# A change to a kernel

A Trainium2 kernel in Tile. Each change is traced through the code before it is run; then its result is given, and at the end why.

## The inputs

From the reference program:

~~~python
D_MODEL = 1024
BATCH = 1
SEQ = 1024
DEPTH = 1
DEC_BATCH = 1
DEC_SEQ = 64
PAST_LEN = 512
CHUNK = 64
RET_HEADS = 4
RET_DK = 128
RET_DV = 128
GLA_HEADS = 4
GLA_DK = 64
GLA_DV = 128
GLA_RANK = 16
GLA_TAU = 16.0
D_FF = 2816
CONV_W = 3
ROPE_BASE = 10000.0
EPS = 1e-6
RET_W = RET_HEADS * RET_DV
GLA_W = GLA_HEADS * GLA_DV
MIX_W = RET_W + GLA_W
IN_WIDTHS = (RET_HEADS * RET_DK, RET_HEADS * RET_DK, RET_W, RET_W,
             GLA_HEADS * GLA_DK, GLA_HEADS * GLA_DK, GLA_W, GLA_W, GLA_RANK)
D_IN = sum(IN_WIDTHS)
kernel_name = "hybrid_retention_gla_convffn_stream_step"
_drawn_inputs = setup_inputs
def setup_inputs(seed: int = 0) -> dict:
    key = jax.random.key(seed)
    ks = jax.random.split(key, 24)
    n = jax.random.normal
    f = jnp.float32
    return {
        "x_prompt": n(ks[0], (BATCH, SEQ, D_MODEL), f),
        "x_sample": n(ks[1], (DEC_BATCH, DEC_SEQ, D_MODEL), f),
        "c_prompt": n(ks[2], (BATCH, D_MODEL), f),
        "c_sample": n(ks[3], (DEC_BATCH, D_MODEL), f),
        "state_ret": 0.5 * n(ks[4], (DEPTH, DEC_BATCH, RET_HEADS, RET_DK, RET_DV), f),
        "state_gla": 0.5 * n(ks[5], (DEPTH, DEC_BATCH, GLA_HEADS, GLA_DK, GLA_DV), f),
        "cache_ffn_conv": n(ks[6], (DEPTH, DEC_BATCH, CONV_W - 1, D_FF), f),
        "w_ada": 0.3 * D_MODEL ** -0.5 * n(ks[7], (DEPTH, D_MODEL, 6 * D_MODEL), f),
        "b_ada": 0.02 * n(ks[8], (DEPTH, 6 * D_MODEL), f),
        "g_norm_mix": 1.0 + 0.05 * n(ks[9], (DEPTH, D_MODEL), f),
        "w_in": D_MODEL ** -0.5 * n(ks[10], (DEPTH, D_MODEL, D_IN), f),
        "w_a2": GLA_RANK ** -0.5 * n(ks[11], (DEPTH, GLA_RANK, GLA_HEADS * GLA_DK), f),
        "b_a2": 0.1 * n(ks[12], (DEPTH, GLA_HEADS * GLA_DK), f),
        "g_ret_norm": 1.0 + 0.05 * n(ks[13], (DEPTH, RET_W), f),
        "g_gla_norm": 1.0 + 0.05 * n(ks[14], (DEPTH, GLA_W), f),
        "w_out": MIX_W ** -0.5 * n(ks[15], (DEPTH, MIX_W, D_MODEL), f),
        "g_norm_ffn": 1.0 + 0.05 * n(ks[16], (DEPTH, D_MODEL), f),
        "w_ffn_in": D_MODEL ** -0.5 * n(ks[17], (DEPTH, D_MODEL, 2 * D_FF), f),
        "conv_w": 0.5 * n(ks[18], (DEPTH, CONV_W, D_FF), f),
        "conv_b": 0.02 * n(ks[19], (DEPTH, D_FF), f),
        "w_ffn_out": D_FF ** -0.5 * n(ks[20], (DEPTH, D_FF, D_MODEL), f),
        "g_final": 1.0 + 0.05 * n(ks[21], (D_MODEL,), f),
    }
def setup_inputs(seed=0):
    import zlib
    import numpy as np
    out = dict(_drawn_inputs(seed))
    spreads = {}
    factors = {'state_gla': 5.733,
     'cache_ffn_conv': 5.81,
     'g_ret_norm': 8.0,
     'g_gla_norm': 8.0,
     'conv_b': 34.574}
    for name, (base, spread) in spreads.items():
        noise = np.random.default_rng([zlib.crc32(name.encode()), seed]).standard_normal(out[name].shape)
        drawn = base * np.exp(spread * noise) if base else spread * noise
        out[name] = __import__('jax').numpy.asarray(drawn.astype(out[name].dtype))
    for name, factor in factors.items():
        out[name] = (out[name] * factor).astype(out[name].dtype)
    return out
~~~

## The kernel

This version passes the check below. Parts that the changes do not touch are left out, as marked.

~~~python
from contextlib import ExitStack
import numpy as np
import concourse.bass as bass
import concourse.tile as tile
from concourse import mybir
from concourse.masks import make_identity
from concourse._compat import with_exitstack
F32 = mybir.dt.float32
F32R = mybir.dt.float32r
I32 = mybir.dt.int32
AF = mybir.ActivationFunctionType
ALU = mybir.AluOpType
PSUM = bass.MemoryType.PSUM
P = 128
D = 1024
KD = D // P
SEQ = 1024
SMP = 64
CW = 384
NC3 = 3
WID = (384, 384, 320)
FF = 2816
NF = FF // P
EPS = 1e-6
RH = 4
DK = 128
GTAU = 16.0
PAST = 512
ROPE_BASE = 10000.0
LEVELS = (64, 32, 16, 8, 4, 2, 1)
FGROUPS = (2,) * 11
C_RQ, C_RK, C_RV, C_RG, C_GQ, C_GK, C_GV, C_GR, C_GA = (
    0, 512, 1024, 1536, 2048, 2304, 2560, 3072, 3584)
LOG_G = [float(np.log1p(-(2.0 ** (-5.0 - h)))) for h in range(RH)]
@with_exitstack
def stream_step_kernel(
    ctx, tc,
    x_prompt, x_sample, c_prompt, c_sample, state_ret, state_gla, cache_ffn_conv,
    w_ada, b_ada, g_norm_mix, w_in, w_a2, b_a2, g_ret_norm, g_gla_norm, w_out,
    g_norm_ffn, w_ffn_in, conv_w, conv_b, w_ffn_out, g_final,
    t_cos, t_sin, t_dec, t_xi, t_zeta, t_mask,
    y_prompt, y_sample, o_ret_p, o_gla_p, o_cache_p, o_ret_s, o_gla_s, o_cache_s,
):
    nc = tc.nc
    V, S, G, T = nc.vector, nc.scalar, nc.gpsimd, nc.tensor
    const = ctx.enter_context(tc.tile_pool(name="const", bufs=1))
    wp = ctx.enter_context(tc.tile_pool(name="wp", bufs=3))
    actp = ctx.enter_context(tc.tile_pool(name="actp", bufs=48))
    small = ctx.enter_context(tc.tile_pool(name="small", bufs=4))
    mxg = ctx.enter_context(tc.tile_pool(name="mxg", bufs=12))
    ps_mm = ctx.enter_context(tc.tile_pool(name="ps_mm", bufs=3, space=PSUM))
    ps_sc = ctx.enter_context(tc.tile_pool(name="ps_sc", bufs=2, space=PSUM))
    ps_o = ctx.enter_context(tc.tile_pool(name="ps_o", bufs=2, space=PSUM))
    ps_st = ctx.enter_context(tc.tile_pool(name="ps_st", bufs=1, space=PSUM))
    def bank(pool=ps_mm, tag="mm"):
        return pool.tile([P, 512], F32, tag=tag, name=tag)
    ident = const.tile([P, P], F32, name="ident")
    make_identity(nc, ident)
    ones = const.tile([P, 1], F32, name="ones")
    G.memset(ones, 1.0)
    zeros = const.tile([P, 64], F32, name="zeros")
    G.memset(zeros, 0.0)
    def rows(ap):
        return ap.rearrange("(k p) -> k p", p=P)
    def wload(src, nk, ncol):
        raw = wp.tile([P, nk, ncol], F32, tag="raw", name="raw", bufs=3)
        nc.sync.dma_start(out=raw, in_=src.rearrange("(k p) c -> p k c", p=P))
        return raw
    def wsplit(raw, nk, ncol):
        hi = wp.tile([P, nk, ncol], F32R, tag="hi", name="hi", bufs=3)
        lo = wp.tile([P, nk, ncol], F32R, tag="lo", name="lo", bufs=3)
        S.copy(out=hi, in_=raw)
        V.tensor_tensor(out=lo, in0=raw, in1=hi.bitcast(F32), op=ALU.subtract)
        return hi, lo
    def weights(src, nk, ncol):
        return wsplit(wload(src, nk, ncol), nk, ncol)
    def mm3(out, trip):
        n = len(trip)
        for i, (sh, sl, mh, ml) in enumerate(trip):
            T.matmul(out, sh, mh, start=(i == 0), stop=False)
            T.matmul(out, sh, ml, start=False, stop=False)
            T.matmul(out, sl, mh, start=False, stop=(i == n - 1))
    def act_pair():
        return (actp.tile([P, CW], F32R, tag="act", name="act_hi"),
                actp.tile([P, CW], F32R, tag="act", name="act_lo"))
    def rsqrt(v, n, tag):
        ii = small.tile([P, n], I32, tag=tag + "i", name=tag + "i", bufs=2)
        V.tensor_scalar(out=ii, in0=v.bitcast(I32), scalar1=1, scalar2=None,
                        op0=ALU.logical_shift_right)
        jj = small.tile([P, n], I32, tag=tag + "j", name=tag + "j", bufs=2)
        V.tensor_scalar(out=jj, in0=ii, scalar1=-1, scalar2=0x5F3759DF,
                        op0=ALU.mult, op1=ALU.add)
        r = jj.bitcast(F32)
        for it in range(3):
            a = small.tile([P, n], F32, tag=f"{tag}a", name=tag + "a", bufs=2)
            V.scalar_tensor_tensor(out=a, in0=v, scalar=-0.5, in1=r, op0=ALU.mult, op1=ALU.mult)
            V.tensor_tensor(out=a, in0=a, in1=r, op=ALU.mult)
            r2 = small.tile([P, n], F32, tag=f"{tag}r", name=tag + "r", bufs=3)
            V.scalar_tensor_tensor(out=r2, in0=a, scalar=1.5, in1=r, op0=ALU.add, op1=ALU.mult)
            r = r2
        return r
    NV1 = 92
    v1r = const.tile([NV1, P], F32, name="v1r")
    off = {}
    at = 0
    for name, src, n in (("cp", c_prompt[0], 8), ("cs", c_sample[0], 8), ("bada", b_ada[0], 48),
                         ("gmix", g_norm_mix[0], 8), ("gret", g_ret_norm[0], 4),
                         ("ggla", g_gla_norm[0], 4), ("gffn", g_norm_ffn[0], 8),
                         ("ba2", b_a2[0], 2)):
        nc.scalar.dma_start(out=v1r[at:at + n, :], in_=rows(src))
        off[name] = at
        at += n
    NV1 = at
    v1 = const.tile([P, NV1], F32, name="v1")
    pv = bank(ps_st, "st")
    T.transpose(out=pv[:, 0:NV1], in_=v1r[0:NV1, :], identity=ident[0:NV1, 0:NV1])
    V.tensor_copy(out=v1, in_=pv[:, 0:NV1])
    def vec(name, i=0, n=1):
        return v1[:, off[name] + i:off[name] + i + n]
    csil = const.tile([P, KD, 2], F32, name="csil")
    S.activation(out=csil.rearrange("p k j -> p j k"),
                 in_=v1[:, off["cp"]:off["cp"] + 16].rearrange("p (j k) -> p j k", j=2),
                 func=AF.Silu)
    A1 = const.tile([P, KD, 2], F32, name="A1")
    B1 = const.tile([P, KD, 2], F32, name="B1")
    A2 = const.tile([P, KD, 2], F32, name="A2")
    B2 = const.tile([P, KD, 2], F32, name="B2")
    G1 = const.tile([P, KD, 2], F32, name="G1")
    G2 = const.tile([P, KD, 2], F32, name="G2")
    bp1 = const.tile([P, 48], F32, name="bp1")
    V.tensor_scalar(out=bp1, in0=vec("bada", 0, 48), scalar1=1.0, scalar2=None, op0=ALU.add)
    def mod_write(dst, k, which, psum):
        col = which * 8 + k
        if which in (1, 4):
            g = vec("gmix" if which == 1 else "gffn", k)
            V.tensor_scalar(out=dst[:, k, :], in0=psum, scalar1=bp1[:, col:col + 1], scalar2=g,
                            op0=ALU.add, op1=ALU.mult)
        else:
            V.tensor_scalar(out=dst[:, k, :], in0=psum, scalar1=vec("bada", col), scalar2=None,
                            op0=ALU.add)
    def load_x(c, k2):
        xt = wp.tile([P, 3, 256], F32, tag="raw", name="xt", bufs=3)
        cs = slice(k2 * 256, (k2 + 1) * 256)
        nb = 3 if c < 2 else 2
        nc.sync.dma_start(out=xt[:, 0:nb, :], in_=x_prompt[0, c * CW:c * CW + nb * P, cs]
                          .rearrange("(j p) d -> p j d", p=P))
        if c == 2:
            G.memset(xt[SMP:P, 2, :], 0.0)
            nc.sync.dma_start(out=xt[0:SMP, 2, :], in_=x_sample[0, :, cs])
        return xt
    attn_ctx = ExitStack()
    headp = attn_ctx.enter_context(tc.tile_pool(name="headp", bufs=1, reuse_waits="tile"))
    attn = None
    xs = {}
    def load_chunk(c):
        for t in range(c * 3, c * 3 + 3):
            xt = headp.tile([P, D], F32, tag="xs", name="xs", bufs=9)
            if t < 8:
                nc.sync.dma_start(out=xt, in_=x_prompt[0, t * P:(t + 1) * P, :])
            else:
                G.memset(xt[SMP:P, :], 0.0)
                nc.sync.dma_start(out=xt[0:SMP, :], in_=x_sample[0])
            xs[t] = xt
    def norm_chunk(c):
        ssq = small.tile([P, 3], F32, tag="ssq", name="ssq", bufs=3)
        for j in range(3):
            junk = wp.tile([P, D], F32, tag="lo", name="junk", bufs=3)
            S.activation(out=junk, in_=xs[c * 3 + j], func=AF.Square, accum_out=ssq[:, j:j + 1])
        vv = small.tile([P, 3], F32, tag="vv", name="vv", bufs=3)
        V.tensor_scalar(out=vv, in0=ssq, scalar1=1.0 / D, scalar2=EPS, op0=ALU.mult, op1=ALU.add)
        rstd = rsqrt(vv, 3, "n")
        for j in range(3):
            V.tensor_scalar(out=xs[c * 3 + j], in0=xs[c * 3 + j], scalar1=rstd[:, j:j + 1],
                            scalar2=None, op0=ALU.mult)
    def ada_load(which, q):
        c0 = which * D + q * 256
        out = []
        for k4 in range(2):
            wa = headp.tile([P, 4, 256], F32, tag="wa", name="wa", bufs=6)
            nc.sync.dma_start(out=wa, in_=w_ada[0, k4 * 512:(k4 + 1) * 512, c0:c0 + 256]
                              .rearrange("(k p) c -> p k c", p=P))
            out.append(wa)
        return out
    def mod_pe(which, dst, q):
        wa = ada_load(which, q)
        pm = bank(ps_st, "st")
        for i in range(2):
            for kk in range(KD):
                T.matmul(pm[:, 2 * i:2 * i + 2], wa[kk // 4][:, kk % 4, i * P:(i + 1) * P],
                         csil[:, kk, :], start=(kk == 0), stop=(kk == KD - 1))
        for i in range(2):
            mod_write(dst, q * 2 + i, which, pm[:, 2 * i:2 * i + 2])
    def mod_dve(which, dst, q, quick):
        wa = ada_load(which, q)
        accs = [headp.tile([P, 256], F32, tag=f"acc{j}", name=f"acc{j}", bufs=2)
                for j in range(2)]
        for kk in range(KD):
            for j in range(2):
                w = wa[kk // 4][:, kk % 4, :]
                if kk == 0:
                    V.tensor_scalar(out=accs[j], in0=w, scalar1=csil[:, kk, j:j + 1],
                                    scalar2=None, op0=ALU.mult)
                else:
                    V.scalar_tensor_tensor(out=accs[j], in0=w, scalar=csil[:, kk, j:j + 1],
                                           in1=accs[j], op0=ALU.mult, op1=ALU.add)
        pm = bank(ps_st, "st")
        if quick:
            for i in range(2):
                for j in range(2):
                    T.matmul(pm[:, 2 * i + j:2 * i + j + 1], accs[j][:, i * P:(i + 1) * P], ones,
                             start=True, stop=True)
            src = pm
        else:
            for i in range(2):
                for j in range(2):
                    n = 2 * i + j
                    T.transpose(out=pm[:, n * P:(n + 1) * P], in_=accs[j][:, i * P:(i + 1) * P],
                                identity=ident)
            src = small.tile([P, 4], F32, tag="msum", name="msum", bufs=2)
            V.tensor_reduce(out=src, in_=pm.rearrange("p (n q) -> p n q", q=P),
                            axis=mybir.AxisListType.X, op=ALU.add)
        for i in range(2):
            mod_write(dst, q * 2 + i, which, src[:, 2 * i:2 * i + 2])
    h = [[None] * KD for _ in range(NC3)]
    def make_h(c, k):
        pt = bank(ps_sc, "sc")
        for j in range(3):
            T.transpose(out=pt[:, j * P:(j + 1) * P], in_=xs[c * 3 + j][:, k * P:(k + 1) * P],
                        identity=ident)
        hf = headp.tile([P, CW], F32, tag="hf", name="hf", bufs=3)
        for lo_, hi_, j in (((0, CW, 0),) if c < 2 else ((0, 256, 0), (256, CW, 1))):
            V.tensor_scalar(out=hf[:, lo_:hi_], in0=pt[:, lo_:hi_], scalar1=A1[:, k, j:j + 1],
                            scalar2=B1[:, k, j:j + 1], op0=ALU.mult, op1=ALU.add)
        hh, hl = act_pair()
        S.copy(out=hh, in_=hf)
        G.tensor_tensor(out=hl, in0=hf, in1=hh.bitcast(F32), op=ALU.subtract)
        h[c][k] = (hh, hl)
    load_chunk(0)
    norm_chunk(0)
    for q in range(4):
        mod_dve(1, A1, q, True)
        mod_pe(0, B1, q)
        if q in (1, 2):
            load_chunk(q)
            norm_chunk(q)
        for k in (2 * q, 2 * q + 1):
            make_h(0, k)
    for c in (1, 2):
        for k in range(KD):
            make_h(c, k)
    def win(c0, ncol=P, k0=0, nk=KD):
        return weights(w_in[0, k0 * P:(k0 + nk) * P, c0:c0 + ncol], nk, ncol)
    def proj(c0, evac, src=None, acts=None):
        hi, lo = win(c0) if src is None else src
        for c in range(NC3):
            ps = bank()
            w = WID[c]
            a = (acts or h)[c]
            mm3(ps[:, 0:w], [(hi[:, k, :], lo[:, k, :], a[k][0][:, 0:w], a[k][1][:, 0:w])
                             for k in range(KD)])
            evac(c, w, ps)
    mix = [[None] * KD for _ in range(NC3)]
    def gate_evac(m):
        def f(c, w, ps):
            mt = mxg.tile([P, CW], F32, tag="mx", name="mix", bufs=12)
            S.activation(out=mt[:, 0:w], in_=ps[:, 0:w], func=AF.Silu)
            mix[c][m] = mt
        return f
    def late_gate(m):
        def f(c, w, ps):
            gt = attn.tile([P, CW], F32, tag="t1", name="gate", bufs=3)
            S.activation(out=gt[:, 0:w], in_=ps[:, 0:w], func=AF.Silu)
            mt = mix[c][m]
            V.tensor_tensor(out=mt[:, 0:w], in0=mt[:, 0:w], in1=gt[:, 0:w], op=ALU.mult)
        return f
    for m in range(4):
        proj(C_GR + m * P, gate_evac(4 + m))
    for which, dst in ((2, G1), (4, A2), (3, B2), (5, G2)):
        for q in range(4):
            mod_dve(which, dst, q, False)
    attn_ctx.close()
    attn_ctx = ExitStack()
    attn = attn_ctx.enter_context(tc.tile_pool(name="attn", bufs=3, reuse_waits="tile"))
    gla_ctx = ExitStack()
    glap = gla_ctx.enter_context(tc.tile_pool(name="glap", bufs=3, reuse_waits="tile"))
    tmask = glap.tile([P, 128 + 64 * len(LEVELS)], I32, name="tmask", bufs=1)
    wa2 = glap.tile([32, 256], F32, name="wa2", bufs=1)
    nc.scalar.dma_start(out=tmask, in_=t_mask)
    for r in range(2):
        nc.scalar.dma_start(out=wa2[16 * r:16 * r + 16, :], in_=w_a2[0])
    qbd = []
    for i in range(3):
        z = glap.tile([P, 3, 2, 64], F32, name=f"qbd{i}", bufs=1)
        G.memset(z, 0.0)
        qbd.append(z)
    sbd = []
    for i in range(3):
        z = glap.tile([P, 2, P], F32, name=f"sbd{i}", bufs=1)
        G.memset(z, 0.0)
        sbd.append(z)
    rga = wp.tile([P, KD, 16], F32, tag="rga", name="rga", bufs=1)
    nc.sync.dma_start(out=rga, in_=w_in[0, :, C_GA:C_GA + 16].rearrange("(k p) c -> p k c", p=P))
    wga = wp.tile([P, KD, 32], F32R, tag="wga", name="wga", bufs=1)
    wgb = wp.tile([P, KD, 32], F32R, tag="wgb", name="wgb", bufs=1)
    S.copy(out=wga[:, :, 0:16], in_=rga)
    V.tensor_tensor(out=wga[:, :, 16:32], in0=rga, in1=wga[:, :, 0:16].bitcast(F32),
                    op=ALU.subtract)
    S.copy(out=wgb[:, :, 0:16], in_=rga)
    S.copy(out=wgb[:, :, 16:32], in_=zeros[:, 0:1, None].broadcast_to([P, KD, 16]))
    ga = []
    for c in range(NC3):
        w = WID[c]
        ps = bank()
        for k in range(KD):
            T.matmul(ps[0:32, 0:w], wga[:, k, :], h[c][k][0][:, 0:w], start=(k == 0), stop=False)
            T.matmul(ps[0:32, 0:w], wgb[:, k, :], h[c][k][1][:, 0:w], start=False,
                     stop=(k == KD - 1))
        gt = glap.tile([32, CW], F32, tag="ga", name="ga", bufs=3)
        S.copy(out=gt[:, 0:w], in_=ps[0:32, 0:w])
        ga.append(gt)
    def vproj(c0):
        u = [win(c0, 256, 0, 4), win(c0, 256, 4, 4)]
        vt = []
        for c in range(NC3):
            v = attn.tile([P, 3, 256], F32, tag="v", name="v", bufs=3)
            for j in range(3):
                ps = bank()
                trip = []
                for k in range(KD):
                    hi, lo = u[k // 4]
                    a = h[c][k]
                    sl = slice(j * P, (j + 1) * P)
                    trip.append((a[0][:, sl], a[1][:, sl], hi[:, k % 4, :], lo[:, k % 4, :]))
                mm3(ps[:, 0:256], trip)
                S.copy(out=v[:, j, :], in_=ps[:, 0:256])
            vt.append(v)
        return vt
    def ragged(tag, pool=None):
        t = (pool or attn).tile([P, CW], F32, tag=tag, name=tag, bufs=3)
        return t
    def gla_pair(p):
        bt = []
        for c in range(NC3):
            w = WID[c]
            px = bank(ps_sc, "sc")
            T.matmul(px[:, 0:w], wa2[:, p * P:(p + 1) * P], ga[c][:, 0:w], start=True, stop=True)
            e = attn.tile([P, CW], F32, tag="t1", name="e", bufs=3)
            mn = attn.tile([P, CW], F32, tag="t2", name="mn", bufs=3)
            S.activation(out=e[:, 0:w], in_=px[:, 0:w], func=AF.Abs, bias=vec("ba2", p))
            V.tensor_scalar(out=mn[:, 0:w], in0=px[:, 0:w], scalar1=vec("ba2", p), scalar2=0.0,
                            op0=ALU.add, op1=ALU.min)
            S.activation(out=e[:, 0:w], in_=e[:, 0:w], func=AF.Exp, scale=-1.0)
            S.activation(out=e[:, 0:w], in_=e[:, 0:w], func=AF.Ln, bias=1.0)
            if w < CW:
                G.memset(mn[:, w:CW], 0.0)
            G.tensor_tensor(out=mn[:, 0:w], in0=mn[:, 0:w], in1=e[:, 0:w], op=ALU.subtract)
            b = glap.tile([P, CW], F32, tag="b", name="b", bufs=3)
            for j in range(3):
                sl = slice(j * P, (j + 1) * P)
                V.tensor_tensor_scan(out=b[:, sl], data0=ones.broadcast_to([P, P]),
                                     data1=mn[:, sl], initial=0.0, op0=ALU.mult, op1=ALU.add)
            bt.append(b)
        qt, kt = [], []
        def ev(lst, tag, scale):
            def f(c, w, ps):
                t = attn.tile([P, CW], F32, tag=tag, name=tag, bufs=3)
                if w < CW:
                    G.memset(t[:, w:CW], 0.0)
                if scale is None:
                    V.tensor_copy(out=t[:, 0:w], in_=ps[:, 0:w])
                else:
                    V.tensor_scalar(out=t[:, 0:w], in0=ps[:, 0:w], scalar1=scale, scalar2=None,
                                    op0=ALU.mult)
                lst.append(t)
            return f
        proj(C_GQ + p * P, ev(qt, "q", 0.125))
        proj(C_GK + p * P, ev(kt, "k", None))
        vt = vproj(C_GV + p * 256)
        sst = None
        for c in range(NC3):
            q, k, b, v = qt[c], kt[c], bt[c], vt[c]
            b3 = b.rearrange("p (j t) -> p j t", t=P)
            att = glap.tile([P, 3, 2, P], F32, tag="att", name="att", bufs=1)
            G.memset(att, 0.0)
            for hd in range(2):
                r = slice(hd * 64, hd * 64 + 64)
                pd = bank(ps_sc, "sc")
                for j in range(3):
                    T.matmul(pd[:, j * P:(j + 1) * P], k[r, j * P:(j + 1) * P],
                             q[r, j * P:(j + 1) * P], start=True, stop=True)
                V.copy_predicated(
                    out=att[:, :, hd, :],
                    mask=tmask[:, 0:P][:, None, :].broadcast_to([P, 3, P]),
                    data=pd[:, 0:CW].rearrange("p (j t) -> p j t", t=P))
            for li, cc in enumerate(LEVELS):
                nb = CW // (2 * cc)
                bv = b.rearrange("p (n t) -> p n t", t=2 * cc)
                dd = attn.tile([P, CW], F32, tag="t1", name="dd", bufs=3)
                dv = dd.rearrange("p (n t) -> p n t", t=2 * cc)
                G.tensor_tensor(out=dv, in0=bv,
                                in1=bv[:, :, cc - 1:cc].broadcast_to([P, nb, 2 * cc]),
                                op=ALU.subtract)
                S.activation(out=dv[:, :, 0:cc], in_=dv[:, :, 0:cc], func=AF.Exp,
                             scale=-1.0 / GTAU)
                S.activation(out=dv[:, :, cc:2 * cc], in_=dv[:, :, cc:2 * cc], func=AF.Exp,
                             scale=1.0 / GTAU)
                kk = attn.tile([P, CW], F32, tag="t2", name="kk", bufs=3)
                V.tensor_tensor(out=kk, in0=k, in1=dd, op=ALU.mult)
                z = qbd[li % 3]
                qv = q.rearrange("p (j n two t) -> p j n two t", j=3, two=2, t=cc)
                d5 = dd.rearrange("p (j n two t) -> p j n two t", j=3, two=2, t=cc)
                for hd in range(2):
                    r = slice(hd * 64, hd * 64 + 64)
                    zo = z[r, :, hd, :].rearrange("p j (n t) -> p j n t", t=cc)
                    V.tensor_tensor(out=zo, in0=qv[r, :, :, 1, :], in1=d5[r, :, :, 1, :],
                                    op=ALU.mult)
                pl = bank(ps_sc, "sc")
                for j in range(3):
                    T.matmul(pl[:, j * P:(j + 1) * P], kk[:, j * P:(j + 1) * P],
                             z[:, j, :, :], start=True, stop=True)
                ao = att.rearrange("p j h (n two t) -> p (j h) n two t", two=2, t=cc)
                mo = 128 + 64 * li
# ... lines 423 to 427 left out
            qe = attn.tile([P, CW], F32, tag="qe", name="qe", bufs=2)
            S.activation(out=qe, in_=b, func=AF.Exp, scale=1.0 / GTAU)
            G.tensor_tensor(out=qe, in0=qe, in1=q, op=ALU.mult)
            eL = small.tile([P, 3], F32, tag="eL", name="eL", bufs=2)
            S.activation(out=eL, in_=b3[:, :, P - 1], func=AF.Exp, scale=1.0 / GTAU)
            kh = attn.tile([P, CW], F32, tag="t1", name="kh", bufs=3)
            kh3 = kh.rearrange("p (j t) -> p j t", t=P)
            G.tensor_tensor(out=kh3, in0=b3, in1=b3[:, :, P - 1:P].broadcast_to([P, 3, P]),
                            op=ALU.subtract)
            S.activation(out=kh, in_=kh, func=AF.Exp, scale=-1.0 / GTAU)
            V.tensor_tensor(out=kh, in0=kh, in1=k, op=ALU.mult)
            pk = bank(ps_sc, "sc")
            for j in range(3):
                T.transpose(out=pk[:, j * P:(j + 1) * P], in_=kh[:, j * P:(j + 1) * P],
                            identity=ident)
            khT = attn.tile([P, CW], F32, tag="kT", name="khT", bufs=2)
            V.tensor_copy(out=khT, in_=pk[:, 0:CW])
            on = attn.tile([P, 3, 2, P], F32, tag="on", name="on", bufs=1)
            st = small.tile([P, 6, 6], F32, tag="bst", name="bst", bufs=2)
            mv = small.tile([P, 6, 2], F32, tag="bmv", name="bmv", bufs=2)
            for j in range(3):
                gi = c * 3 + j
                if gi == 8:
                    sst = sbd[2]
                    for hd in range(2):
                        nc.sync.dma_start(out=sst[hd * 64:hd * 64 + 64, hd, :],
                                          in_=state_gla[0, 0, 2 * p + hd])
                po = bank(ps_o, "o")
                if sst is not None:
                    T.matmul(po[:, 0:256], qe[:, j * P:(j + 1) * P], sst, start=True, stop=False)
                for hd in range(2):
                    T.matmul(po[:, hd * P:(hd + 1) * P], att[:, j, hd, :],
                             v[:, j, hd * P:(hd + 1) * P], start=(sst is None),
                             stop=(sst is None or hd == 1))
                S.copy(out=on[:, j, :, :], in_=po[:, 0:256])
                for hd in range(2):
                    V.bn_stats(out=st[:, 2 * j + hd, :], in_=on[:, j, hd, :])
                    V.bn_aggr(out=mv[:, 2 * j + hd, :], in_=st[:, 2 * j + hd, :])
                pst = bank(ps_st, "st")
                T.matmul(pst[:, 0:256], khT[:, j * P:(j + 1) * P], v[:, j, :], start=True,
                         stop=True)
                ns = sbd[gi % 2]
                for hd in range(2):
                    r = slice(hd * 64, hd * 64 + 64)
                    if sst is None:
                        V.tensor_copy(out=ns[r, hd, :], in_=pst[r, hd * P:(hd + 1) * P])
                    else:
                        V.scalar_tensor_tensor(out=ns[r, hd, :], in0=sst[r, hd, :], scalar=eL[r, j:j + 1],
                                               in1=pst[r, hd * P:(hd + 1) * P], op0=ALU.mult,
                                               op1=ALU.add)
                sst = ns
                if gi >= 7:
                    dst = o_gla_p if gi == 7 else o_gla_s
                    for hd in range(2):
                        nc.sync.dma_start(out=dst[0, 0, 2 * p + hd],
                                          in_=ns[hd * 64:hd * 64 + 64, hd, :])
            ms = small.tile([P, 6], F32, tag="ms", name="ms", bufs=2)
            V.tensor_tensor(out=ms, in0=mv[:, :, 0], in1=mv[:, :, 0], op=ALU.mult)
            V.scalar_tensor_tensor(out=ms, in0=ms, scalar=EPS, in1=mv[:, :, 1], op0=ALU.add,
                                   op1=ALU.add)
            rs = rsqrt(ms, 6, "g")
            for j in range(3):
# ... lines 490 to 494 left out
            for hd in range(2):
                pt = bank(ps_sc, "sc")
                for j in range(3):
                    T.transpose(out=pt[:, j * P:(j + 1) * P], in_=on[:, j, hd, :], identity=ident)
                mt = mix[c][4 + 2 * p + hd]
                V.scalar_tensor_tensor(out=mt[:, 0:w], in0=pt[:, 0:w],
                                       scalar=vec("ggla", 2 * p + hd), in1=mt[:, 0:w],
                                       op0=ALU.mult, op1=ALU.mult)
    def ret_head(hd, vt, vo):
        qt, kt = [], []
        def ev(lst, tag):
            def f(c, w, ps):
                s0 = c * CW
                t1 = attn.tile([P, CW], F32, tag="t1", name="t1", bufs=3)
                t2 = attn.tile([P, CW], F32, tag="t2", name="t2", bufs=3)
                V.tensor_tensor(out=t1[:, 0:w], in0=ps[:, 0:w], in1=tcos[:, s0:s0 + w],
                                op=ALU.mult)
                V.tensor_tensor(out=t2[0:64, 0:w], in0=ps[64:128, 0:w],
                                in1=tsin[64:128, s0:s0 + w], op=ALU.mult)
                V.tensor_tensor(out=t2[64:128, 0:w], in0=ps[0:64, 0:w],
                                in1=tsin[0:64, s0:s0 + w], op=ALU.mult)
                t = attn.tile([P, CW], F32, tag=tag, name=tag, bufs=3)
                if w < CW:
                    G.memset(t[:, w:CW], 0.0)
                G.tensor_tensor(out=t[:, 0:w], in0=t1[:, 0:w], in1=t2[:, 0:w], op=ALU.add)
                lst.append(t)
            return f
        proj(C_RQ + hd * P, ev(qt, "q"))
        proj(C_RK + hd * P, ev(kt, "k"))
        g = LOG_G[hd]
        sst = None
        for c in range(NC3):
            q, k, v = qt[c], kt[c], vt[c]
            psc = bank(ps_sc, "sc")
            for j in range(3):
                sl = slice(j * P, (j + 1) * P)
                T.matmul(psc[:, sl], k[:, sl], q[:, sl], start=True, stop=True)
            att = attn.tile([P, 3, P], F32, tag="qs", name="ratt", bufs=2)
            V.tensor_tensor(out=att, in0=psc[:, 0:CW].rearrange("p (j t) -> p j t", t=P),
                            in1=tdec[:, hd, None, :].broadcast_to([P, 3, P]), op=ALU.mult)
            qx = attn.tile([P, 3, P], F32, tag="qe", name="qx", bufs=2)
            G.tensor_tensor(out=qx, in0=q.rearrange("p (j t) -> p j t", t=P),
                            in1=txi[:, hd, None, :].broadcast_to([P, 3, P]), op=ALU.mult)
            pk = bank(ps_sc, "sc")
            for j in range(3):
                sl = slice(j * P, (j + 1) * P)
                T.transpose(out=pk[:, sl], in_=k[:, sl], identity=ident)
            kz = attn.tile([P, CW], F32, tag="kT", name="kz", bufs=2)
            if c < 2:
                S.activation(out=kz, in_=pk[:, 0:CW], func=AF.Copy, scale=tzeta[:, hd:hd + 1])
            else:
                S.activation(out=kz[:, 0:256], in_=pk[:, 0:256], func=AF.Copy,
                             scale=tzeta[:, hd:hd + 1])
                S.activation(out=kz[:, 256:CW], in_=pk[:, 256:CW], func=AF.Copy,
                             scale=tzeta[:, RH + hd:RH + hd + 1])
            on = attn.tile([P, 3, P], F32, tag="on", name="ron", bufs=1)
            st = small.tile([P, 3, 6], F32, tag="bst", name="bst", bufs=2)
            mv = small.tile([P, 3, 2], F32, tag="bmv", name="bmv", bufs=2)
            po = bank(ps_o, "o")
            for j in range(3):
                gi = c * 3 + j
                sl = slice(j * P, (j + 1) * P)
                if gi == 8:
                    sst = small.tile([P, P], F32, tag="state", name="rstate", bufs=4)
                    nc.sync.dma_start(out=sst, in_=state_ret[0, 0, hd])
                T.matmul(po[:, sl], att[:, j, :], v[:, j, vo:vo + P], start=True,
                         stop=(sst is None))
                if sst is not None:
                    T.matmul(po[:, sl], qx[:, j, :], sst, start=False, stop=True)
                S.copy(out=on[:, j, :], in_=po[:, sl])
                V.bn_stats(out=st[:, j, :], in_=on[:, j, :])
                V.bn_aggr(out=mv[:, j, :], in_=st[:, j, :])
                pst = bank(ps_st, "st")
                T.matmul(pst[:, 0:P], kz[:, sl], v[:, j, vo:vo + P], start=True, stop=True)
                ns = small.tile([P, P], F32, tag="state", name="rstate", bufs=4)
                if sst is None:
                    V.tensor_copy(out=ns, in_=pst[:, 0:P])
                else:
                    gl = float(np.exp(g * (P if gi < 8 else SMP)))
                    V.scalar_tensor_tensor(out=ns, in0=sst, scalar=gl, in1=pst[:, 0:P],
                                           op0=ALU.mult, op1=ALU.add)
                sst = ns
                if gi >= 7:
                    nc.sync.dma_start(out=(o_ret_p if gi == 7 else o_ret_s)[0, 0, hd], in_=ns)
            ve = small.tile([P, 3], F32, tag="ve", name="ve", bufs=2)
            V.tensor_scalar(out=ve, in0=mv[:, :, 1], scalar1=EPS, scalar2=None, op0=ALU.add)
            rs = rsqrt(ve, 3, "r")
            for j in range(3):
                V.tensor_scalar(out=on[:, j, :], in0=on[:, j, :],
                                scalar1=mv[:, j, 0:1], scalar2=rs[:, j:j + 1], op0=ALU.subtract,
                                op1=ALU.mult)
            pt = bank(ps_sc, "sc")
            for j in range(3):
                T.transpose(out=pt[:, j * P:(j + 1) * P], in_=on[:, j, :], identity=ident)
            w = WID[c]
            mt = retp.tile([P, CW], F32, tag="mx", name="mix", bufs=12)
# ... lines 591 to 595 left out
    retp = attn_ctx.enter_context(tc.tile_pool(name="retp", bufs=1, reuse_waits="tile"))
    tcos = retp.tile([P, SEQ + SMP], F32, name="tcos")
    tsin = retp.tile([P, SEQ + SMP], F32, name="tsin")
    tdec = retp.tile([P, RH, P], F32, name="tdec")
    txi = retp.tile([P, RH, P], F32, name="txi")
    tzeta = retp.tile([P, 2 * RH], F32, name="tzeta")
# ... lines 602 to 622 left out
    ffn = ctx.enter_context(tc.tile_pool(name="ffn", bufs=2, reuse_waits="tile"))
    cwr = ffn.tile([88, P], F32, name="cwr", bufs=1)
    nc.scalar.dma_start(out=cwr[0:66, :], in_=conv_w[0].rearrange("j (f p) -> (j f) p", p=P))
    nc.scalar.dma_start(out=cwr[66:88, :], in_=rows(conv_b[0]))
    chr_ = ffn.tile([44, P], F32, name="chr", bufs=1)
    nc.scalar.dma_start(out=chr_, in_=cache_ffn_conv[0, 0].rearrange("j (f p) -> (j f) p", p=P))
    cw = ffn.tile([P, 88], F32, name="cw", bufs=1)
    ch = ffn.tile([P, 44], F32, name="ch", bufs=1)
    pv = bank(ps_st, "st")
    T.transpose(out=pv[:, 0:88], in_=cwr, identity=ident[0:88, 0:88])
    T.transpose(out=pv[:, 88:132], in_=chr_, identity=ident[0:44, 0:44])
    V.tensor_copy(out=cw, in_=pv[:, 0:88])
    V.tensor_copy(out=ch, in_=pv[:, 88:132])
    tails = ffn.tile([P, 2, 2, NF], F32, name="tails", bufs=1)
# ... lines 637 to 639 left out
    def parts(c):
        return ((0, WID[c], 0),) if c < 2 else ((0, 256, 0), (256, 320, 1))
    for c in range(NC3):
        w = WID[c]
        for k in range(KD):
# ... lines 645 to 650 left out
            xt = (mxg if k < 4 else ffn).tile([P, CW], F32, tag="mx", name="x2", bufs=12)
            S.copy(out=xt[:, 0:w], in_=pt[:, 0:w])
            x2[c][k] = xt
        sqs = ffn.tile([P, CW], F32, tag="sqs", name="sqs", bufs=2)
        for m in range(KD):
# ... lines 656 to 665 left out
            else:
                sq = ffn.tile([P, CW], F32, tag="yf", name="sq", bufs=2)
# ... lines 668 to 670 left out
        vv = small.tile([P, 3], F32, tag="vv", name="vv", bufs=3)
# ... lines 672 to 675 left out
        V.tensor_scalar(out=vv, in0=pn[:, 0:3], scalar1=1.0 / D, scalar2=EPS, op0=ALU.mult,
                        op1=ALU.add)
# ... lines 678 to 682 left out
        for k in range(KD):
            tt = ffn.tile([P, CW], F32, tag="cv", name="tt", bufs=2)
# ... lines 685 to 694 left out
    AB = SEQ + SMP + 4
    SS = SEQ + 2
    def cwv(j, f):
        return cw[:, j * NF + f:j * NF + f + 1]
    def ffn_tile(f):
        ab = ffn.tile([P, AB], F32, tag="ab", name="ab", bufs=2)
# ... lines 701 to 703 left out
        def eva(c, w, ps):
            if c < 2:
                S.copy(out=ab[:, 2 + c * CW:2 + c * CW + w], in_=ps[:, 0:w])
            else:
                S.copy(out=ab[:, 2 + 768:2 + SEQ], in_=ps[:, 0:256])
                S.copy(out=ab[:, SS + 2:SS + 2 + SMP], in_=ps[:, 256:320])
        proj(f * P, eva, src=weights(w_ffn_in[0, :, f * P:(f + 1) * P], KD, P), acts=h2)
        cv = ffn.tile([P, AB], F32, tag="cv", name="cv", bufs=2)
        n = AB - 2
        V.tensor_scalar(out=cv[:, 0:n], in0=ab[:, 0:n], scalar1=cwv(0, f),
                        scalar2=cw[:, 66 + f:67 + f], op0=ALU.mult, op1=ALU.add)
        V.scalar_tensor_tensor(out=cv[:, 0:n], in0=ab[:, 1:n + 1], scalar=cwv(1, f),
                               in1=cv[:, 0:n], op0=ALU.mult, op1=ALU.add)
        V.scalar_tensor_tensor(out=cv[:, 0:n], in0=ab[:, 2:n + 2], scalar=cwv(2, f),
                               in1=cv[:, 0:n], op0=ALU.mult, op1=ALU.add)
        G.tensor_copy(out=tails[:, 0, :, f], in_=ab[:, SEQ:SEQ + 2])
        G.tensor_copy(out=tails[:, 1, :, f], in_=ab[:, AB - 2:AB])
        S.activation(out=cv[:, 0:n], in_=cv[:, 0:n], func=AF.Silu)
        ys = []
        def evu(c, w, ps):
            yf = ffn.tile([P, CW], F32, tag="yf", name="yf", bufs=2)
# ... lines 725 to 731 left out
            yh = ffn.tile([P, CW], F32R, tag="y", name="yh", bufs=18)
            yl = ffn.tile([P, CW], F32R, tag="y", name="yl", bufs=18)
# ... lines 734 to 767 left out
    for s, dst in ((0, o_cache_p), (1, o_cache_s)):
        pc = bank(ps_st, "st")
        T.transpose(out=pc[0:2 * NF, 0:P], in_=tails[:, s, :, :].rearrange("p j f -> p (j f)"),
                    identity=ident)
        cs = small.tile([2 * NF, P], F32, tag="cs", name="cs", bufs=2)
        V.tensor_copy(out=cs, in_=pc[0:2 * NF, 0:P])
        nc.sync.dma_start(out=dst[0, 0].rearrange("j (f p) -> (j f) p", p=P), in_=cs)
    gfin = wp.tile([P, D], F32, tag="hi", name="gfin", bufs=3)
    nc.scalar.dma_start(out=gfin, in_=g_final[None, :].broadcast_to([P, D]))
    for t in range(9):
        c, j = divmod(t, 3)
        n = P if t < 8 else SMP
        ss = small.tile([P, 2], F32, tag="fss", name="fss", bufs=2)
        halves = []
        for hf in range(2):
# ... lines 783 to 786 left out
            junk = wp.tile([P, 512], F32, tag="lo", name="junk", bufs=3)
            S.activation(out=junk[0:n], in_=pt[0:n], func=AF.Square, accum_out=ss[0:n, hf:hf + 1])
            halves.append(pt)
        vv = small.tile([P, 1], F32, tag="fvv", name="fvv", bufs=2)
        V.tensor_tensor(out=vv[0:n], in0=ss[0:n, 0:1], in1=ss[0:n, 1:2], op=ALU.add)
        if n < P:
            G.memset(vv[n:P], 1.0)
        V.tensor_scalar(out=vv, in0=vv, scalar1=1.0 / D, scalar2=EPS, op0=ALU.mult, op1=ALU.add)
        rstd = rsqrt(vv, 1, "f")
        yt = wp.tile([P, D], F32, tag="raw", name="yt", bufs=3)
# ... lines 797 to 831 left out
_INS = ["x_prompt", "x_sample", "c_prompt", "c_sample", "state_ret", "state_gla",
        "cache_ffn_conv", "w_ada", "b_ada", "g_norm_mix", "w_in", "w_a2", "b_a2", "g_ret_norm",
        "g_gla_norm", "w_out", "g_norm_ffn", "w_ffn_in", "conv_w", "conv_b", "w_ffn_out", "g_final"]
_TAB = ["t_cos", "t_sin", "t_dec", "t_xi", "t_zeta", "t_mask"]
_OUTS = [(1, 1024, 1024), (1, 64, 1024), (1, 1, 4, 128, 128), (1, 1, 4, 64, 128), (1, 1, 2, 2816),
         (1, 1, 4, 128, 128), (1, 1, 4, 64, 128), (1, 1, 2, 2816)]
def kernel(**inputs):
# ... lines 839 to 843 left out
    for name in _INS + _TAB:
        a = np.ascontiguousarray(inputs[name] if name in _INS else tabs[name])
        arrays[f"in_{name}_dram"] = a
        args.append(nc.dram_tensor(f"in_{name}_dram", a.shape, mybir.dt.from_np(a.dtype),
                                   kind="ExternalInput").ap())
    for i, shape in enumerate(_OUTS):
        args.append(nc.dram_tensor(f"out_{i}_dram", shape, F32, kind="ExternalOutput").ap())
# ... lines 851 to 855 left out
~~~

## The check

Each version is built for the chip and then run in the instruction-level simulator with its race detector on. The run must end, and the outputs must be finite and agree with the reference within bounds. A version can fail by a data race, a semaphore race, a deadlock, NaN or inf, wrong values, a read of memory that it has not written, or a refusal by the build. The simulator fills memory that was never written with NaN and refuses most reads of bytes that still belong to an earlier tile. Tile gives a tile its slot at its first write; tiles of one tag take their slots in the order in which the code first writes them, while other ready work may be reordered; a deadlock over slots is found when the kernel is built.

## Change 1, to the kernel above

~~~diff
--- before.py
+++ after.py
@@ -121,6 +121,15 @@
     S.activation(out=csil.rearrange("p k j -> p j k"),
                  in_=v1[:, off["cp"]:off["cp"] + 16].rearrange("p (j k) -> p j k", j=2),
                  func=AF.Silu)
+    csa = const.tile([P, KD, 4], F32R, name="csa")
+    csb = const.tile([P, KD, 4], F32R, name="csb")
+    V.tensor_copy(out=csa[:, :, 0:2], in_=csil)
+    V.tensor_tensor(out=csa[:, :, 2:4], in0=csil, in1=csa[:, :, 0:2].bitcast(F32),
+                    op=ALU.subtract)
+    V.tensor_copy(out=csb[:, :, 0:2], in_=csil)
+    V.tensor_copy(out=csb[:, :, 2:4], in_=zeros[:, 0:16].rearrange("p (k j) -> p k j", j=2))
+    sel = const.tile([4, 2], F32, name="sel")
+    V.tensor_tensor(out=sel, in0=ident[0:4, 0:2], in1=ident[0:4, 2:4], op=ALU.add)
     A1 = const.tile([P, KD, 2], F32, name="A1")
     B1 = const.tile([P, KD, 2], F32, name="B1")
     A2 = const.tile([P, KD, 2], F32, name="A2")
@@ -172,55 +181,58 @@
         for j in range(3):
             V.tensor_scalar(out=xs[c * 3 + j], in0=xs[c * 3 + j], scalar1=rstd[:, j:j + 1],
                             scalar2=None, op0=ALU.mult)
-    def ada_load(which, q):
+    def mod_quick(which, dst, q):
         c0 = which * D + q * 256
-        out = []
+        pr = bank(ps_st, "st")
         for k4 in range(2):
-            wa = headp.tile([P, 4, 256], F32, tag="wa", name="wa", bufs=6)
+            wa = headp.tile([P, 4, 256], F32, tag="wa", name="wa", bufs=3)
             nc.sync.dma_start(out=wa, in_=w_ada[0, k4 * 512:(k4 + 1) * 512, c0:c0 + 256]
                               .rearrange("(k p) c -> p k c", p=P))
-            out.append(wa)
-        return out
-    def mod_pe(which, dst, q):
-        wa = ada_load(which, q)
+            wh = headp.tile([P, 4, 256], F32R, tag="wah", name="wah", bufs=2)
+            wl = headp.tile([P, 4, 256], F32R, tag="wal", name="wal", bufs=2)
+            S.copy(out=wh, in_=wa)
+            V.tensor_tensor(out=wl, in0=wa, in1=wh.bitcast(F32), op=ALU.subtract)
+            for k in range(4):
+                kk = k4 * 4 + k
+                T.matmul(pr[0:4, 0:256], csa[:, kk, :], wh[:, k, :], start=(kk == 0), stop=False)
+                T.matmul(pr[0:4, 0:256], csb[:, kk, :], wl[:, k, :], start=False,
+                         stop=(kk == KD - 1))
+        rw = headp.tile([4, 256], F32, tag="rw", name="rw", bufs=2)
+        S.copy(out=rw, in_=pr[0:4, 0:256])
         pm = bank(ps_st, "st")
         for i in range(2):
-            for kk in range(KD):
-                T.matmul(pm[:, 2 * i:2 * i + 2], wa[kk // 4][:, kk % 4, i * P:(i + 1) * P],
-                         csil[:, kk, :], start=(kk == 0), stop=(kk == KD - 1))
+            T.matmul(pm[:, 2 * i:2 * i + 2], rw[:, i * P:(i + 1) * P], sel, start=True, stop=True)
         for i in range(2):
             mod_write(dst, q * 2 + i, which, pm[:, 2 * i:2 * i + 2])
-    def mod_dve(which, dst, q, quick):
-        wa = ada_load(which, q)
-        accs = [headp.tile([P, 256], F32, tag=f"acc{j}", name=f"acc{j}", bufs=2)
+    def mod_piece(which, dst, q, pool):
+        accs = [pool.tile([P, 512], F32, tag=f"acc{j}", name=f"acc{j}", bufs=1)
                 for j in range(2)]
-        for kk in range(KD):
-            for j in range(2):
-                w = wa[kk // 4][:, kk % 4, :]
-                if kk == 0:
-                    V.tensor_scalar(out=accs[j], in0=w, scalar1=csil[:, kk, j:j + 1],
-                                    scalar2=None, op0=ALU.mult)
-                else:
-                    V.scalar_tensor_tensor(out=accs[j], in0=w, scalar=csil[:, kk, j:j + 1],
-                                           in1=accs[j], op0=ALU.mult, op1=ALU.add)
-        pm = bank(ps_st, "st")
-        if quick:
-            for i in range(2):
+        for k2 in range(4):
+            c0 = which * D + q * 512
+            raw = wload(w_ada[0, k2 * 256:(k2 + 1) * 256, c0:c0 + 512], 2, 512)
+            for k in range(2):
+                kk = k2 * 2 + k
                 for j in range(2):
-                    T.matmul(pm[:, 2 * i + j:2 * i + j + 1], accs[j][:, i * P:(i + 1) * P], ones,
-                             start=True, stop=True)
-            src = pm
-        else:
-            for i in range(2):
-                for j in range(2):
-                    n = 2 * i + j
-                    T.transpose(out=pm[:, n * P:(n + 1) * P], in_=accs[j][:, i * P:(i + 1) * P],
-                                identity=ident)
-            src = small.tile([P, 4], F32, tag="msum", name="msum", bufs=2)
-            V.tensor_reduce(out=src, in_=pm.rearrange("p (n q) -> p n q", q=P),
+                    if kk == 0:
+                        V.tensor_scalar(out=accs[j], in0=raw[:, k, :],
+                                        scalar1=csil[:, kk, j:j + 1], scalar2=None,
+                                        op0=ALU.mult)
+                    else:
+                        V.scalar_tensor_tensor(out=accs[j], in0=raw[:, k, :],
+                                               scalar=csil[:, kk, j:j + 1], in1=accs[j],
+                                               op0=ALU.mult, op1=ALU.add)
+        sums = small.tile([P, 4, 2], F32, tag="msum", name="msum", bufs=2)
+        for j in range(2):
+            pm = bank(ps_st, "st")
+            for i in range(4):
+                T.transpose(out=pm[:, i * P:(i + 1) * P], in_=accs[j][:, i * P:(i + 1) * P],
+                            identity=ident)
+            V.tensor_reduce(out=sums[:, :, j], in_=pm.rearrange("p (n q) -> p n q", q=P),
                             axis=mybir.AxisListType.X, op=ALU.add)
-        for i in range(2):
-            mod_write(dst, q * 2 + i, which, src[:, 2 * i:2 * i + 2])
+        for i in range(4):
+            mod_write(dst, q * 4 + i, which, sums[:, i, :])
+    pieces = [(which, dst, q) for which, dst in ((2, G1), (4, A2), (3, B2), (5, G2))
+              for q in range(2)]
     h = [[None] * KD for _ in range(NC3)]
     def make_h(c, k):
         pt = bank(ps_sc, "sc")
@@ -237,9 +249,12 @@
         h[c][k] = (hh, hl)
     load_chunk(0)
     norm_chunk(0)
+    first = {}
     for q in range(4):
-        mod_dve(1, A1, q, True)
-        mod_pe(0, B1, q)
+        mod_quick(1, A1, q)
+        mod_quick(0, B1, q)
+        if q < 3:
+            first[q] = weights(w_in[0, :, C_GR + q * P:C_GR + (q + 1) * P], KD, P)
         if q in (1, 2):
             load_chunk(q)
             norm_chunk(q)
@@ -274,10 +289,7 @@
             V.tensor_tensor(out=mt[:, 0:w], in0=mt[:, 0:w], in1=gt[:, 0:w], op=ALU.mult)
         return f
     for m in range(4):
-        proj(C_GR + m * P, gate_evac(4 + m))
-    for which, dst in ((2, G1), (4, A2), (3, B2), (5, G2)):
-        for q in range(4):
-            mod_dve(which, dst, q, False)
+        proj(C_GR + m * P, gate_evac(4 + m), src=first.get(m))
     attn_ctx.close()
     attn_ctx = ExitStack()
     attn = attn_ctx.enter_context(tc.tile_pool(name="attn", bufs=3, reuse_waits="tile"))
@@ -298,10 +310,10 @@
         z = glap.tile([P, 2, P], F32, name=f"sbd{i}", bufs=1)
         G.memset(z, 0.0)
         sbd.append(z)
-    rga = wp.tile([P, KD, 16], F32, tag="rga", name="rga", bufs=1)
+    rga = glap.tile([P, KD, 16], F32, tag="rga", name="rga", bufs=1)
     nc.sync.dma_start(out=rga, in_=w_in[0, :, C_GA:C_GA + 16].rearrange("(k p) c -> p k c", p=P))
-    wga = wp.tile([P, KD, 32], F32R, tag="wga", name="wga", bufs=1)
-    wgb = wp.tile([P, KD, 32], F32R, tag="wgb", name="wgb", bufs=1)
+    wga = glap.tile([P, KD, 32], F32R, tag="wga", name="wga", bufs=1)
+    wgb = glap.tile([P, KD, 32], F32R, tag="wgb", name="wgb", bufs=1)
     S.copy(out=wga[:, :, 0:16], in_=rga)
     V.tensor_tensor(out=wga[:, :, 16:32], in0=rga, in1=wga[:, :, 0:16].bitcast(F32),
                     op=ALU.subtract)
@@ -374,8 +386,10 @@
                 lst.append(t)
             return f
         proj(C_GQ + p * P, ev(qt, "q", 0.125))
+        mod_piece(*pieces.pop(0), attn)
         proj(C_GK + p * P, ev(kt, "k", None))
         vt = vproj(C_GV + p * 256)
+        mod_piece(*pieces.pop(0), attn)
         sst = None
         for c in range(NC3):
             q, k, b, v = qt[c], kt[c], bt[c], vt[c]
@@ -520,6 +534,7 @@
                 lst.append(t)
             return f
         proj(C_RQ + hd * P, ev(qt, "q"))
+        mod_piece(*pieces.pop(0), attn)
         proj(C_RK + hd * P, ev(kt, "k"))
         g = LOG_G[hd]
         sst = None
~~~

### Trace

1. Hunks in order.
 - Const hunk: new `csa`, `csb` [P,8,4] F32R, `sel` [4,2], all in `const`.
 - Mod hunk: `ada_load`, `mod_pe`, `mod_dve` go. `mod_quick` comes, with tags `wa` (3 slots), `wah`, `wal`, `rw` (2 each) and two `st` banks. `mod_piece` comes, with tags `acc0`, `acc1` (1 slot), `raw`, `msum` [P,4,2], and `st`. A list `pieces` of 8 is made.
 - Prologue: `mod_quick(1, A1, q)`, `mod_quick(0, B1, q)`, and `first[q]` weights for q<3.
 - Gate loop: `src=first.get(m)`; the late modulation loop goes.
 - `rga`, `wga`, `wgb` move from `wp` to `glap`.
 - `gla_pair` calls `mod_piece` twice; `ret_head` calls it once.

2. Constants. `csa[:, :, 0:2]` is the rounded silu and 2:4 the residual; `csb[:, :, 0:2]` is the rounded silu and 2:4 zero from `zeros[:, 0:16]`, viewed (8,2). All 4 columns of both are written before use. `sel` = ident[0:4,0:2] + ident[0:4,2:4]: rows 0..3 give (1,0),(0,1),(1,0),(0,1). Both inputs start at partition 0. So `rw.T @ sel` sums row j with row j+2. This is the intended sum.

3. `mod_quick` arithmetic. Stationary `csa[:, kk, :]` is K=128, M=4; moving `wh[:, k, :]` is 256 columns; the output `pr[0:4, 0:256]` is 1 KiB of one bank. Rows 0,1 gather c_hi·w_hi + c_hi·w_lo; rows 2,3 gather c_lo·w_hi + 0. The sum is the three-term split product. `start` is true only at kk=0 and `stop` on the last `csb` matmul at kk=7. `rw` takes 4×256, then `rw[:, i*P:(i+1)*P]` (K=4, M=128) with `sel` (K=4, N=2) fills pm columns 2i..2i+1. Each second-stage matmul is a group of its own with start and stop; the second start clears bits, not data, as the Trainium skill's PSUM page says, and nothing accumulates afterwards. Shapes agree.

4. Is `ps_st` with one slot able to hold `pr` and then `pm`? `pr` is first written by kk=0, last read by `S.copy(out=rw...)`; `pm` is first written after. `pm` needs rw, which needs only pr. No cycle. In the prologue nothing else uses `st` before except `pv`, closed by its copy to `v1`.

5. `wa` with 3 slots, `wah`/`wal` with 2: each trip k4 writes wa, then wh, wl, then 8 matmuls. At call 1 the slots are wa0,wa1; call 2 wa2,wa0. The release of wa0 needs the copy and the subtract of call 1, both already issued. Every later tile waits only for earlier work.

6. `mod_quick(0, B1, q)`: `mod_write` with which=0 uses vec("bada", k), as before; which=1 uses bp1 and gmix with k = q*2+i, col = 8+k ≤ 15. Reads of PSUM by V with `[P,1]` scalars from SBUF: legal. A1[:, k, :] is [P,2], psum [P,2]. Before, the quick case also passed PSUM.

7. `first` weights. `weights` takes one `raw`, one `hi`, one `lo` slot of 3. Held until `proj` in the gate loop: q=0,1,2 hold all three `hi` slots and all three `lo` slots. Who else uses `hi` or `lo` between? `norm_chunk` writes `junk` with tag `lo`, bufs 3: `junk = wp.tile([P, D], F32, tag="lo", ...)`. Order of first writes in tag `lo`:
 - norm_chunk(0): junk ×3 (slots 0,1,2).
 - q=0: lo of first[0], slot 0.
 - q=1: lo of first[1], slot 1; then load_chunk(1), norm_chunk(1): junk ×3, needing slots 2, 0, 1.
 The first junk takes slot 2 (free once its earlier junk is done). The second junk needs any free slot: first[0].lo and first[1].lo are held; with slot reuse from a free pool, junk 2 takes slot 2 again after junk 1 is released. Whether a slot is assigned in rotation or from the free pool decides this.

8. Test of that point. Tile's scheduler is described as allocating slots from a free pool, so a slot is any free one. junk a,b,c of norm_chunk(1) each pass through the one free slot, released after its Square. Then q=2: in code order `first[2] = weights(...)` comes before `load_chunk(2)`. So lo of first[2] takes the third and last slot. Then norm_chunk(2) needs a `lo` slot for its three `junk` tiles.

9. When is a `lo` slot freed? `first[0]`'s last reader is the mm3 inside `proj(C_GR, ..., src=first[0])` of the gate loop, for c = 0,1,2. Its trip at c=2 reads `h[2][k]`, written by `make_h(2, k)`, which transposes `xs[6..8]` normalised by `norm_chunk(2)`:
 - `V.tensor_scalar(out=xs[c * 3 + j], ..., scalar1=rstd[:, j:j + 1], ...)` needs rstd from `vv` from `ssq`,
 - `ssq` needs `S.activation(out=junk, ..., accum_out=ssq[:, j:j + 1])`,
 - `junk` needs a `lo` slot.
 All three `lo` slots are held by first[0], first[1], first[2], and each is released only after its proj over all three chunks, c=2 included. So junk of chunk 2 waits for the release of first[0].lo; that waits for matmuls on h[2]; those wait for junk. This is a cycle.

10. Can reordering escape? Tiles of one tag are first written in code order, so junk of norm_chunk(2) cannot take a slot before first[2].lo: the q=2 trip writes `if q < 3: first[q] = weights(...)` ahead of `if q in (1, 2): load_chunk(q); norm_chunk(q)`. No `lo` tile sits between to be freed. Does `bufs=3` hold for all of the tag? Both `wsplit` and `junk` name `tag="lo"` in `wp` with `bufs=3`, as printed. The first[q] tiles are distinct and all read later: `first.get(0..2)` feeds `proj` with `hi, lo = ... src`. So three live tiles plus a fourth request, on every schedule. If slots rotate rather than come from a free pool, the cycle appears already at norm_chunk(1), where the second junk would want first[0]'s slot. Either way it does not resolve.

11. Remaining places, briefly.
 - `hi`: first[0..2] fill three slots; no other `hi` tile until gate m=3's `win`, whose wait on first[0] comes after proj 0. Harmless alone.
 - `raw`: freed after the split copies.
 - Gate m=3: `first.get(3)` is None, so `win` runs.
 - `pieces`: 8 entries; gla_pair takes 2 each for 2 pairs, ret_head 1 each for 4 heads, 4+4=8, if each is called once per pair and head; part of `ret_head` and its callers is left out.
 - `mod_piece`: raw [P,2,512] is 4 KiB, as [P,8,128]; columns q*512+i*128 give k = q*4+i, matching `mod_write(dst, q * 4 + i, ...)`. `sums[:, i, :]` is [P,2]. All transposes of 4 blocks fill 512 columns, so the reduce reads only written data.
 - `acc0`/`acc1` at 2 KiB each in `attn`, one slot each; a later call's first writes wait for the previous call's transposes.
 - `rga`/`wga`/`wgb` in `glap`: used only up to and in the `ga` loop, while glap is open.

12. Forecast: the arithmetic of the new modulation closes on every line. The fault is met first at slot assignment: `lo` has three slots, held by the three preloaded weights until projections that depend on norm_chunk(2), whose `junk` needs a fourth. It is certain on every schedule, and the build finds the cycle. A deadlock is expected.

Verdict before the run: it deadlocks (chance of passing: 4 in 100).

### Result

The version deadlocked.

~~~text
DeadlockException: Deadlock detected!
Tile junk_481 (needed by I-482, InstActivation from kernel.py::177) is waiting for a slot of tag 'lo' of pool 'wp' (bufs=3); all of that tag's slots are held by lo_237, lo_335, lo_470.
Tile hi_1036 (needed by I-1038, InstTensorCopy from kernel.py::72) is waiting for a slot of tag 'hi' (without tag= or offset=, a tile's tag is its name) of pool 'wp' (bufs=3); all of that tag's slots are held by hi_236, hi_334, hi_469.
Tile raw_1346 (needed by I-1347, InstDMACopy from kernel.py::67) is waiting for a slot of tag 'raw' (without tag= or offset=, a tile's tag is its name) of pool 'wp' (bufs=3); all of that tag's slots are held by raw_1034, raw_1250, raw_1340.
If the tiles on a line above must be live at the same time, raise bufs= for their tag or give some of them another tag.
  line 866, in kernel: with tile.TileContext(nc) as tc:
~~~

## Trying a fix

Steps 8 to 10 found this fault: junk_481 is the fourth claimant of the three `lo` slots, held by lo_237, lo_335 and lo_470 of `first`. The chunk norm must precede the third preload. Separate junk storage would need scarce SBUF; reordering needs none.

~~~diff
--- before.py
+++ after.py
@@ -254,9 +254,9 @@
         mod_quick(1, A1, q)
         mod_quick(0, B1, q)
-        if q < 3:
-            first[q] = weights(w_in[0, :, C_GR + q * P:C_GR + (q + 1) * P], KD, P)
         if q in (1, 2):
             load_chunk(q)
             norm_chunk(q)
+        if q < 3:
+            first[q] = weights(w_in[0, :, C_GR + q * P:C_GR + (q + 1) * P], KD, P)
         for k in (2 * q, 2 * q + 1):
             make_h(0, k)
~~~

At q=2 only two preloads hold `lo`, so the three junk tiles pass through the third slot before the last preload takes it. Gate m=3 can then wait for `first[0]` without a cycle, and the queued `hi` and `raw` lines should clear. No storage is added. The printed pools with `attn` and `retp` come to about 207 KiB of 208, so a hidden allocation or a later fault in the new pieces is the remaining risk. Chance of passing: 88 in 100.

The patched version passed the check.

The run confirms that norming the chunk before the preload cures the fault; nothing was run on a chip. All three preloads stay, but `first[2]`'s `lo` waits for a junk slot, and the swap at q = 1 is not proven needed. "The chunk norm must precede the third preload" is too strong: by the printed code `junk` could instead use `headp`'s `wal` slots, also 4 KiB each. The space total was not tested separately.

## Why change 1 failed

The rule, stated under "The check", is that tiles of one tag are first written in code order, so a scratch tile written after the preloads cannot take its slot before them.

Before the change the same `junk` line was safe, because no `hi`/`lo` weight pair was made until all the norms had been written.

On a chip. The build stops while the instructions are being ordered, so no program exists and nothing reaches a chip.

The trace in hindsight. The forecast was right, and steps 9 and 10 decided it.

Step 7's "junk ×3, needing slots 2, 0, 1" assumed rotation, and the end of that step and step 10 treated that as open. The result settles it: the wait arises with three weights held, so `norm_chunk(1)` had passed through the one free slot. The patched version relies on the same thing at q = 2, where two preloads are held and the junk tiles share the third slot.

Step 1's "two `st` banks" is loosely worded: `ps_st` has `bufs=1`, so two tiles share one slot in turn, as step 4 then says. The `pieces` count in step 11 rested on callers left out.

To carry over. When a change loads weights ahead of the loop that consumes them, count the live tiles of each tag against `bufs`, and check whether a later tile of that tag, such as a scratch output, must be written before those consumers can run.
